# Hybrid transformer layer: gated dilated self-attention, cross-attention and MLP

A Trainium2 kernel in raw Bass, and a series of changes to it. Each change is traced through the code, then its result is given.

The kernel is written with explicit semaphores: each engine runs its own program, and fp32 operands are split into high and low f32r parts so that products keep precision. Self-attention goes through eight head pairs; `pair_steps` gives one list of events that all compute engines follow, with 16 score steps and 8 output tiles per pair, and `G` products that project the next pair's V, Q and K in between. A step's scores go to `psS[u % 2]`, the DVE takes the maximum, ScalarE the exponential, TensorE transposes the result back into `psS[u % 2]`, and ScalarE, DVE and GpSimd form `pT_all`, `pT_hi` and `pT_lo` in turn. Output tiles pass through `psO`, `o_low` and the two `y_out` slots and are stored by GpSimd's DMA queue. Counting semaphores such as `pT_all_done`, `tile_out`, `o_out`, `y_stored` and `y_free` order the reuse of every buffer; the output projection, cross-attention and MLP follow.

## The inputs

The reference program's inputs, by name, type and shape:

~~~text
x: float32 [1, 1024, 1024]
mem: float32 [1, 256, 1024]
g_mix: float32 [1024]
w_in: float32 [1024, 3080]
b_forget: float32 [8]
w_out: float32 [1024, 1024]
g_xattn: float32 [1024]
g_mem: float32 [1024]
w_xq: float32 [1024, 1024]
w_xk: float32 [1024, 1024]
w_xv: float32 [1024, 1024]
w_xo: float32 [1024, 1024]
g_mlp: float32 [1024]
w_up: float32 [1024, 4096]
w_down: float32 [4096, 1024]
g_final: float32 [1024]
~~~

## The kernel

This version passes the check below. Parts that the changes do not touch are left out, as marked.

~~~python
import math
from contextlib import ExitStack
import numpy as np
import concourse.bass as bass
from concourse import mybir
P = 128
T = 1024
D = 1024
KT = D // P
TT = T // P
HALF = 512
N_MEM = 256
MT = N_MEM // P
HEAD = 64
PAIRS = 8
STEPS = 16
X_HEADS = 4
D_FF = 4096
GROUPS = D_FF // HALF
EPS = 1e-6
NEG = -1e30
DILATIONS = ((128, 1), (512, 4), (2048, 16))
GATE_COL = 6 * PAIRS // 2 * P
KB = 1024
V_, Q_, K_, GATE_ = range(4)
PAIR_TILES = ((V_, 0), (V_, 1), (Q_, 0), (K_, 0), (Q_, 1), (K_, 1))
FIRST_TILES = ((V_, 0), (Q_, 0), (K_, 0), (GATE_, 0), (GATE_, 1), (V_, 1), (Q_, 1), (K_, 1))
PRODUCTS = 3 * KT
Q_TILES = ((0, 0), (1, 0), (0, 3), (0, 1), (1, 3), (1, 1), (0, 2), (1, 2))
N_Q_TILES = len(Q_TILES)
STEP = tuple((h, 2 * i + odd) for h, i in Q_TILES for odd in range(2))
KEY_BLOCKS = tuple(qb + 1 for _, qb in STEP)
S_BLOCKS = 15
PT_BLOCKS = 22
PT_SIZE = tuple(4 * i + 3 for _, i in Q_TILES)
def pt_start(j):
    return 0 if j % 2 == 0 else PT_BLOCKS - PT_SIZE[j]
def gaps():
    room = []
    for u in range(STEPS):
        n, n1 = KEY_BLOCKS[u], KEY_BLOCKS[(u + 1) % STEPS]
        scores = 0.24 * (1 + (n1 > 4)) + 0.11 * n1
        outputs = 0.12 * 2 * PT_SIZE[u // 2 - 1] / 2 if u % 2 and u > 2 else 0.0
        room.append(max(0.3, 1.1 + 0.3 * n - outputs) + max(0.0, 0.3 + 0.11 * n1 - scores))
    room[-1] += 2.0
    return room
def pair_steps(has_next):
    room = gaps()
    total = PRODUCTS * len(PAIR_TILES) if has_next else 0
    order = []
    done = 0
    complete = None
    for u in range(STEPS):
        if u + 1 < STEPS or has_next:
            order.append(("QK", u + 1))
        order.append(("T", u))
        if u in VT_STEPS and has_next:
            order.append(("VT", VT_STEPS.index(u)))
        if u == STEPS - 1:
            order.append(("RT", 0))
        if u == 0:
            order.append(("last", len(PAIR_TILES) - 1))
        if u > 2 and u % 2:
            order.append(("PV", u // 2 - 1))
        if complete is not None:
            order.append(("tile", complete))
            complete = None
        upto = round(total * sum(room[:u + 1]) / sum(room))
        while done < upto:
            j, r0 = divmod(done, PRODUCTS)
            r1 = min(PRODUCTS, r0 + upto - done)
            order.append(("G", j, r0, r1))
            if r1 == PRODUCTS:
                if complete is not None:
                    order.append(("tile", complete))
                complete = j
            done += r1 - r0
        if not has_next:
            if u in Y_STEPS:
                order.append(("Y", Y_STEPS.index(u)))
            if u - 1 in Y_STEPS:
                k = Y_STEPS.index(u - 1)
                for t in range(2):
                    order.append(("P", t, 3 * k, 3 * k + 3))
        if u == STEPS - 1:
            order.append(("PV", N_Q_TILES - 1))
    return order
X_STEPS = [("S", 0), ("S", 1), ("N", 0), ("S", 2), ("N", 1), ("Q",), ("N", 2),
# ... lines 89 to 94 left out
Q_LAST = ((0, 0), (1, 0), (0, 1), (1, 1))
Y_STEPS = (4, 6, 8, 9, 11, 13, 14)
Y_PRODUCTS = 3 * (PAIRS - 1)
VT_STEPS = (6, 10)
def hybrid_layer(nc, x, mem, g_mix, w_in, b_forget, w_out, g_xattn, g_mem, w_xq, w_xk, w_xv, w_xo,
                 g_mlp, w_up, w_down, g_final, ident_c, masks_c, bias_c, out):
    f32, f32r = mybir.dt.float32, mybir.dt.float32r
    ALU, ACT, AX = mybir.AluOpType, mybir.ActivationFunctionType, mybir.AxisListType
# ... lines 103 to 105 left out
    def k_rows(w):
        return w.rearrange("(k p) n -> p k n", p=P)
    w_in_k, w_out_k, w_xq_k, w_xk_k, w_xv_k, w_xo_k, w_up_k = map(
        k_rows, (w_in, w_out, w_xq, w_xk, w_xv, w_xo, w_up))
    bias_rows = nc.dram_tensor("bias_rows", (2 * PAIRS, 8, T), f32).ap()
    y_rows = nc.dram_tensor("y_rows", (PAIRS, P, T), f32).ap()
    inv_rows = nc.dram_tensor("inv_rows", (PAIRS, 2 * TT, P), f32).ap()
    base = 16 * KB + 448
    def at(name, shape, dt, kb):
        return nc.alloc_sbuf_tensor_at(name, shape, dt, offset=base + int(kb * KB))
    act_hi = at("act_hi", [P, KT, T], f32r, 0)
    act_lo = at("act_lo", [P, KT, T], f32r, 32)
    X = at("X", [P, TT, D], f32, 64)
# ... lines 119 to 141 left out
    V = [at(f"V{a}", [P, TT, 2, P], f32r, kb) for a, kb in enumerate((198, 114))]
    vT = at("vT", [P, T], f32, 126)
    pT_hi = at("pT_hi", [P, PT_BLOCKS, P], f32r, 64)
    pT_lo = at("pT_lo", [P, PT_BLOCKS, P], f32r, 75)
    pT_all = at("pT_all", [P, PT_BLOCKS, P], f32, 75)
    S = at("S", [P, S_BLOCKS * P], f32, 86)
    y_out = [at(f"y_out{i}", [HEAD, 2 * P], f32, 94 + i) for i in range(2)]
    o_low = at("o_low", [HEAD, 2 * P], f32, 206)
    inv_T = at("inv_T", [P, P], f32, 207)
# ... lines 151 to 184 left out
    with ExitStack() as ctx:
        def sem(name):
            return ctx.enter_context(nc.semaphore(name))
        psS = [ctx.enter_context(nc.psum_tensor(f"psS{i}", [P, 1024], f32)) for i in range(2)]
        psG = [ctx.enter_context(nc.psum_tensor(f"psG{i}", [P, HALF], f32)) for i in range(2)]
        psO = ctx.enter_context(nc.psum_tensor("psO", [P, 2, HALF], f32))
        psX = [psS[0][:], psS[1][:], psO[:].rearrange("p a n -> p (a n)")]
        consts_loaded = sem("consts_loaded")
        b_loaded = sem("b_loaded")
# ... lines 194 to 219 left out
        raw_gate = sem("raw_gate")
        max_gate = sem("max_gate")
        max_done = sem("max_done")
        exp_done = sem("exp_done")
        tr_done = sem("tr_done")
        pT_all_done = sem("pT_all_done")
        pT_hi_done = sem("pT_hi_done")
        pT_lo_done = sem("pT_lo_done")
        pv_done = sem("pv_done")
        o_low_out = sem("o_low_out")
        o_out = sem("o_out")
        sums_turned = sem("sums_turned")
        inv_done = sem("inv_done")
        inv_stored = sem("inv_stored")
        y_stored = sem("y_stored")
        y_free = sem("y_free")
        inv_free = sem("inv_free")
        y_loaded = [sem(f"y_loaded{i}") for i in range(4)]
        y_scaled = sem("y_scaled")
        y_hi = sem("y_hi")
        y_lo = sem("y_lo")
        n_sq = sem("n_sq")
        n_var = sem("n_var")
        n_std = sem("n_std")
        n_chain = sem("n_chain")
        n_hn = sem("n_hn")
        n_tr = sem("n_tr")
        n_hi = sem("n_hi")
        n_lo = sem("n_lo")
        sx_done = sem("sx_done")
        sx_max = sem("sx_max")
# ... lines 251 to 260 left out
        PRO_TILES = len(FIRST_TILES)
        B_TILES = PRO_TILES + 7 * len(PAIR_TILES)
        def pt_places(part, u):
            first, n, even = pt_start(u // 2), KEY_BLOCKS[u], 1 - u % 2
            return part[:, first + even:first + even + 2 * n - 1:2, :]
        def S_of(u):
            n = KEY_BLOCKS[u % STEPS]
            first = 0 if u % 2 == 0 else S_BLOCKS - n
            return S[:, first * P:(first + n) * P]
        QK_COUNT = {j: n + 1 for n, j in enumerate(j for j, (chunk, _) in enumerate(PAIR_TILES) if chunk != V_)}
        LAST = len(PAIR_TILES) - 1
        SPLIT_AT = {("T", 1): 1, ("T", 6): 2, ("T", 14): 3}
        B_BLOCKS = 3 * PAIRS
        def body_tile(p, j):
            return p * len(PAIR_TILES) + (PRO_TILES + j + 1)
        def pair_slot(par, chunk):
            return (3 * (1 - par) + chunk) % 2
        OUT_SLOTS = (3, 4, 5, 6, 0, 1, 2, 7)
        XO_SLOTS = (3, 4, 2, 1, 0, 5, 6, 7)
        X_SLOTS = (3, 4)
        MLP_SLOTS = XO_SLOTS
        OUT_STEPS = (1, 4, 7, 10)
        def raw_of(m):
            if m < 8:
                i = (0, 0, 0, 0, 1, 0, 1, 0)[m]
                return i, (1, 2, 3, 4, 1, 5, 2, 6)[m]
            return m % 2, m // 2 + (3 if m % 2 == 0 else -1)
        N_M, N_C, N_X, N_F = TT, TT + MT, 2 * TT + MT, 3 * TT + MT
        C_OUT, C_XK, C_XV, C_XQ, C_XO, C_MLP = 0, 8, 16, 24, 32, 40
        G_OUT = B_TILES
        G_XK = G_OUT + 2 * TT
        G_XV = G_XK + KT
        G_XQ = G_XV + 2 * KT
        G_PV = G_XQ + 2 * KT
        G_XO = G_PV + 2 * KT
        G_MLP = G_XO + 2 * TT
        MLP_TILES = 8 + 2 * TT
        def sums_region():
            return psS[0][0:2 * TT, HALF:HALF + P]
        def v_region(region):
            return psS[region][:, HALF:2 * HALF].rearrange("p (b h d) -> p b h d", h=2, d=HEAD)
        def out_bank(t):
            if t in (2, 3, 4, 5):
                return psS[(t - 2) // 2][:, (t % 2) * HALF:(t % 2 + 1) * HALF]
            return psG[t % 2][:]
        block = ctx.enter_context(nc.Block())
        def pair_cols(w, p, j):
            c = (p // 4) * 3 * HALF + {V_: 2, Q_: 0, K_: 1}[j] * HALF + (p % 4) * P
            return w[:, :, c:c + P]
        @block.sync
        def _(sp):
            def gain(i, dst, g):
                sp.dma_start(dst[:], g.rearrange("(a d) -> a d", a=1).to_broadcast([P, D])).then_inc(gain_loaded[i], 16)
            def raw_pair(p, j, col=None):
                src = w_in_k[:, :, bass.ds(col, P)] if col is not None else pair_cols(w_in_k, p, j)
                if not isinstance(p, int) or 3 * p + j:
                    sp.wait_ge(lo_done, p * 3 + j)
                    sp.sem_inc(raw_gate, 1)
                sp.dma_start(raw[0][:].rearrange("p (k n) -> p k n", n=P), src).then_inc(rawB, 16)
            def bias(heads, par):
                for h, head in enumerate(heads):
                    for side, dst in ((0, qb_), (1, klb)):
                        rows4 = bias_rows[bass.ds(head, 1), 4 * side:4 * side + 4, :].rearrange("o r n -> (o r) n")
                        sp.dma_start(dst[par][h][HEAD:HEAD + 4, :].bitcast(f32), rows4).then_inc(bias_loaded[par], 16)
            def raw_block(m, i, src, shape):
                sp.wait_ge(lo_done, m + (B_BLOCKS - 1))
                sp.dma_start(shape(raw[i]), src).then_inc(rawC[i], 16)
# ... lines 328 to 350 left out
            def pair_loads(it, p, par):
                static = isinstance(p, int)
                k_col, next_col = (None, None) if static else (
                    sp.snap(((p + 1) // 4) * 1024 + (p + 1) * P + HALF), sp.snap(((p + 2) // 4) * 1024 + (p + 2) * P))
                heads = [2 * p + 2 + h if static else sp.snap(p * 2 + 2 + h) for h in range(2)]
                v_col = None if static else sp.snap(next_col + 2 * HALF)
                turn = None if static else sp.snap(it + 1)
                sp.wait_ge(qk_done, p * 16 + 1)
                bias(heads, 1 - par)
# ... lines 360 to 370 left out
            def two_rows(w, half, i):
                return w[:, 2 * i:2 * i + 2, half * HALF:(half + 1) * HALF]
            def rows(r):
                return r[:].rearrange("p (k n) -> p k n", n=HALF)
            def cols(r):
                return r[:].rearrange("p (k n) -> p k n", n=P)
            def out_block(m):
                if m == 4:
                    sp.wait_ge(pv_done, PAIRS * N_Q_TILES)
                else:
                    before = max([n for n in range(m) if raw_of(n)[0] == raw_of(m)[0]], default=-1)
                    sp.wait_ge(lo_done, B_BLOCKS + before + 1)
                sp.dma_start(rows(raw[raw_of(m)[0]]), two_rows(w_out_k, m // 4, m % 4)).then_inc(rawC[raw_of(m)[0]], 16)
            def y_load(k):
                i = k % 4
                sp.wait_ge(y_stored, 16 * N_Q_TILES * (k + 1))
                sp.wait_ge(inv_stored, 16 * (k + 1))
                if k == 0:
                    sp.wait_ge(tile_done, body_tile(PAIRS - 1, -1))
                if k >= 4:
                    sp.wait_ge(y_scaled, k - 3)
                sp.dma_start(y_raw[k][:], y_rows[k]).then_inc(y_loaded[i], 16)
                for h in range(2):
                    inv = inv_rows[k, h * TT:(h + 1) * TT, :].rearrange("(a q) n -> a (q n)", a=1)
                    sp.dma_start(y_inv[i][h * HEAD:(h + 1) * HEAD, :], inv.to_broadcast([HEAD, T])).then_inc(y_loaded[i], 16)
            out_block(0)
            for k in range(PAIRS - 1):
                y_load(k)
                if k in (1, 3, 6):
                    out_block({1: 1, 3: 2, 6: 3}[k])
            out_block(5)
            out_block(4)
            y_load(PAIRS - 1)
            for t in range(TT):
                if t == 0:
                    sp.wait_ge(pv_done, PAIRS * N_Q_TILES)
                sp.dma_start(X[:, t, :], x_t[t]).then_inc(x_loaded[t], 16)
            gain(2, m_gain, g_mem)
# ... lines 409 to 418 left out
            for m in range(8):
                raw_block(C_XO + m, m % 2, two_rows(w_xo_k, m // 4, m % 4), rows)
                if m == 5:
                    sp.wait_ge(tile_done, G_XO)
                    gain(3, x_gain, g_mlp)
            with sp.Fori(0, GROUPS) as g:
                for i in range(8):
                    if i < 4:
                        raw_block(g * 8 + (C_MLP + i), i % 2, w_up_k[:, :, bass.ds(g * HALF + i * P, P)], cols)
                    else:
                        raw_block(g * 8 + (C_MLP + i), i % 2, w_down[bass.ds(g * HALF + (i - 4) * P, P), :], lambda r: r[:])
            sp.wait_ge(tile_done, G_MLP + (GROUPS - 1) * MLP_TILES + 8)
            gain(4, f_gain, g_final)
            for t in range(TT):
                sp.wait_ge(n_hn, N_F + t + 1)
                sp.dma_start(out_t[t], f_hn[t % 2][:]).then_inc(out_stored[t % 2], 16)
            for i in range(2):
                sp.wait_ge(out_stored[i], 16 * TT // 2)
        @block.gpsimd
        def _(pool):
            pool.sem_inc(y_free, 2)
            pool.sem_inc(inv_free, 1)
            def y_freed(p, u):
                pool.wait_ge(y_stored, p * (16 * N_Q_TILES) + 16 * (u + 1))
                pool.sem_inc(y_free, 1)
            def pair_pool(p, par, has_next):
                for ev in pair_steps(has_next):
                    kind, u = ev[0], ev[1]
                    if kind == "PV":
                        h, i = Q_TILES[u]
                        rows = y_rows[bass.ds(p, 1), h * HEAD:(h + 1) * HEAD, i * 2 * P:(i + 1) * 2 * P]
                        if u == N_Q_TILES - 1:
                            y_freed(p, u - 1)
                        pool.wait_ge(o_out, p * N_Q_TILES + (u + 1))
                        pool.dma_start(rows.rearrange("o d n -> (o d) n"), y_out[u % 2][:]).then_inc(y_stored, 16)
                        if u == N_Q_TILES - 1:
                            y_freed(p, u)
                    elif kind == "T":
                        pool.wait_ge(pT_hi_done, p * 16 + (u + 1))
                        nc.gpsimd.tensor_tensor(pt_places(pT_lo, u), pt_places(pT_all, u), pt_places(pT_hi, u).bitcast(f32),
                                                ALU.subtract).then_inc(pT_lo_done, 1)
                        if u >= 4 and u % 2 == 0:
                            y_freed(p, u // 2 - 2)
                    elif kind == "RT":
                        rows = inv_rows[bass.ds(p, 1), :, :]
                        pool.wait_ge(inv_done, p + 1)
                        pool.dma_start(rows.rearrange("o q n -> (o q) n"), inv_T[par * 32:par * 32 + 2 * TT, :]).then_inc(inv_stored, 16)
                        pool.wait_ge(inv_stored, p * 16 + 16)
                        pool.sem_inc(inv_free, 1)
                    elif kind == "Y":
                        y_scale(u)
            def y_scale(k):
                pool.wait_ge(y_loaded[k % 4], 48 * (k // 4 + 1))
                nc.gpsimd.tensor_tensor(y_raw[k][:], y_raw[k][:], y_inv[k % 4][:], ALU.mult).then_inc(y_scaled, 1)
            with pool.Fori(0, 3) as it:
                for par in range(2):
                    pair_pool(it * 2 + par, par, True)
            pair_pool(6, 0, True)
            pair_pool(7, 1, False)
            y_scale(PAIRS - 1)
        @block.tensor
        def _(pe):
            def split_products(dst, parts, last_inc=None):
# ... lines 482 to 487 left out
            def col_block(slot_hi, slot_lo, k):
                return slot_hi[:, k * P:(k + 1) * P], slot_lo[:, k * P:(k + 1) * P]
# ... lines 490 to 499 left out
            def scores(par, h, qb, u):
                n = (qb + 1) * P
                rows_q = slice(qb * P, (qb + 1) * P)
                for c in range(0, n, HALF):
                    dst = psS[u % 2][:, c:min(n, c + HALF)]
                    keys = slice(c, min(n, c + HALF))
                    nc.tensor.matmul(dst, qhl[par][h][:, rows_q], khh[par][h][:, keys], start=True, stop=False)
                    mm = nc.tensor.matmul(dst, qb_[par][h][:, rows_q], klb[par][h][:, keys], start=False, stop=True)
                mm.then_inc(qk_done, 1)
            def v_transposes(i, region):
                for b in range(4):
                    c = (4 * i + b) * P
                    mm = nc.tensor.transpose(psS[region][:, HALF + b * P:HALF + (b + 1) * P], vT[:, c:c + P], ident[:])
                mm.then_inc(vt_done, 1)
            def norm_tr(n, src):
# ... lines 515 to 517 left out
                for k in range(KT):
                    mm = nc.tensor.transpose(psS[n % 2][:, k * P:(k + 1) * P], src[:, k * P:(k + 1) * P], ident[:])
                mm.then_inc(n_tr, 1)
            pe.wait_ge(consts_loaded, 16)
# ... lines 522 to 544 left out
            def out_product(t, r):
                k, part = divmod(r, 3)
                tok, cs = slice(t * P, (t + 1) * P), slice((k % 2) * HALF, (k % 2 + 1) * HALF)
                hi, lo = w_hi[OUT_SLOTS[k // 2]][:, cs], w_lo[OUT_SLOTS[k // 2]][:, cs]
                a, b = ((act_hi, hi), (act_hi, lo), (act_lo, hi))[part]
                return nc.tensor.matmul(out_bank(t), a[:, k, tok], b, start=(r == 0), stop=(r == PRODUCTS - 1))
            def early_products(t, r0, r1):
                for r in range(r0, r1):
                    if t == 0 and r % 3 == 0:
                        pe.wait_ge(y_lo, r // 3 + 1)
                    if t == 0 and r % 6 == 0:
                        pe.wait_ge(lo_done, B_BLOCKS + C_OUT + r // 6 + 1)
                    if r == 0:
                        pe.wait_ge(tile_out, body_tile(PAIRS - 1, -1))
                    out_product(t, r)
            def pair_pe(p, par, has_next):
                for ev in pair_steps(has_next):
                    kind, u = ev[0], ev[1]
                    h, qb = STEP[u % STEPS]
                    if kind == "T":
                        pe.wait_ge(exp_done, p * 16 + (u + 1))
                        for b in range(qb + 1):
                            mm = nc.tensor.transpose(psS[u % 2][:, b * P:(b + 1) * P], S_of(u)[:, b * P:(b + 1) * P], ident[:])
                        mm.then_inc(tr_done, 1)
                    elif kind == "QK":
                        if u >= 2:
                            pe.wait_ge(pT_all_done, p * 16 + (u - 1))
                        if u == STEPS:
                            pe.wait_ge(tile_out, body_tile(p, 3))
                            pe.wait_ge(bias_loaded[1 - par], bias_count(p, par))
                            scores(1 - par, 0, 0, u)
                        else:
                            if u == 4:
                                pe.wait_ge(tile_out, body_tile(p, -1))
                            elif u == VT_STEPS[0] + 2 and has_next:
                                pe.wait_ge(vt_out, p * 2 + 3)
                            elif u == VT_STEPS[1] + 2 and has_next:
                                pe.wait_ge(vt_out, p * 2 + 4)
                            scores(par, h, qb, u)
                    elif kind == "RT":
                        pe.wait_ge(pT_all_done, p * 16 + 15)
                        nc.tensor.transpose(psS[0][:, HALF:HALF + P], row_sum[par][:], ident[:]).then_inc(sums_turned, 1)
                    elif kind == "P":
                        early_products(*ev[1:])
                    elif kind == "VT":
                        pe.wait_ge(tile_out, body_tile(p, u))
                        v_transposes(u, 0)
                    elif kind == "G":
                        j, r0, r1 = ev[1:]
                        chunk, half = PAIR_TILES[j]
                        if r0 == 0:
                            pe.wait_ge(tile_out, body_tile(p, j - 2))
                            if half == 0:
                                pe.wait_ge(lo_done, p * 3 + (3 + chunk + 1))
                        slot = pair_slot(par, chunk)
                        proj(j, 0, half, r0, r1, [(w_hi[slot], w_lo[slot])])
                    elif kind == "PV":
                        (h, i), first = Q_TILES[u], pt_start(u)
                        if u == 0:
                            pe.wait_ge(vt_out, p * 2 + 2)
                        pe.wait_ge(pT_lo_done, p * 16 + (2 * u + 2))
                        if u >= 2:
                            pe.wait_ge(o_out, p * N_Q_TILES + (u - 1))
                        for b in range(2 * i + 2):
                            n = 1 if b == 2 * i + 1 else 2
                            places = slice(first + 2 * b, first + 2 * b + n)
                            for part in (pT_hi, pT_lo):
                                mm = nc.tensor.matmul(psO[:, u % 2, 0:n * P], V[par][:, b, h, :],
                                                      part[:, places, :].rearrange("p b n -> p (b n)"),
                                                      start=(b == 0 and part is pT_hi), stop=(n == 1 and part is pT_lo))
                        mm.then_inc(pv_done, 1)
            def bias_count(p, par):
                if isinstance(p, int):
                    return 64 * ((p + 1) // 2 + 1)
                return (p + (2 + par)) * 32
# ... lines 620 to 647 left out
            for t in range(TT):
                if t >= 6:
                    pe.wait_ge(tile_out, G_OUT + t - 5)
                for r in range(Y_PRODUCTS if t < 6 else 0, PRODUCTS):
                    mm = out_product(t, r)
                mm.then_inc(tile_done, 1)
            def before_out(half, t):
                if t == 1:
                    for i in range(MT):
                        norm_tr(N_M + i, c_hn[i])
            def last_norm_trs(n0, hn):
                for t in (TT - 2, TT - 1):
                    norm_tr(n0 + t, hn[(n0 + t) % 2])
            residual_product(G_OUT, C_OUT, OUT_SLOTS, N_C, c_hn, (1,), before_out)
            def mem_chunk(g, slot):
                return split_products(psG[g % 2][:, 0:N_MEM],
                                      [(*col_block(w_hi[slot], w_lo[slot], k), mT_hi[:, k, :], mT_lo[:, k, :]) for k in range(KT)])
# ... lines 665 to 690 left out
            def q_tile(i, half, bank):
                tok = slice(half * HALF, (half + 1) * HALF)
                split_products(psG[bank][:], [(*col_block(w_hi[X_SLOTS[i]], w_lo[X_SLOTS[i]], k), act_hi[:, k, tok], act_lo[:, k, tok])
                                              for k in range(KT)]).then_inc(tile_done, 1)
# ... lines 695 to 716 left out
            def x_transposes(t):
                pe.wait_ge(sx_norm, t + 1)
                for b in range(2 * X_HEADS):
                    h, c = divmod(b, 2)
                    mm = nc.tensor.transpose(psX[t % 3][:, b * P:(b + 1) * P], Sx[t % 3][:, h, c * P:(c + 1) * P], ident[:])
                mm.then_inc(sx_tr, 1)
# ... lines 723 to 772 left out
        def _(act):
            def split_hi(dst, src, sem_, *waits):
                for s_, v in waits:
                    act.wait_ge(s_, v)
                nc.scalar.activation(dst, src, ACT.Copy).then_inc(sem_, 1)
            def sq(n, src, *waits):
                for s_, v in waits:
                    act.wait_ge(s_, v)
                if n:
                    act.wait_ge(n_sq, n)
                nc.scalar.activation(psO[:].rearrange("p a n -> p (a n)"), src, ACT.Square, accum_out=sum_sq[:, n % 2:n % 2 + 1]).then_inc(n_sq, 1)
            def root(n):
                i = slice(n % 2, n % 2 + 1)
                act.wait_ge(n_var, n + 1)
                nc.scalar.activation(std[:, i], var[:, i], ACT.Sqrt).then_inc(n_std, 1)
            def norm_hi(n, dst):
                act.wait_ge(n_tr, n + 1)
                nc.scalar.activation(dst, psS[n % 2][:].rearrange("p (k t) -> p k t", t=P), ACT.Copy).then_inc(n_hi, 1)
            def act_tile(t):
                return act_hi[:, :, t * P:(t + 1) * P]
# ... lines 793 to 804 left out
            def qk_hi_out(j, chunk, half, a):
                tok = slice(half * HALF, (half + 1) * HALF)
                for h in range(2):
                    src = psG[j % 2][h * HEAD:(h + 1) * HEAD, :]
                    places = (qhl[a][h][0:HEAD, tok], qb_[a][h][0:HEAD, tok]) if chunk == Q_ else \
                             (khh[a][h][0:HEAD, tok], khh[a][h][HEAD:P, tok])
                    for dst in places:
                        e = nc.scalar.activation(dst, src, ACT.Copy, scale=1.0 / math.sqrt(HEAD) if chunk == Q_ else 1.0)
                e.then_inc(qk_hi, 1)
            for j, (chunk, half) in enumerate(FIRST_TILES):
# ... lines 815 to 826 left out
            def exp_step(u, value, par):
                act.wait_ge(max_done, value)
                h, qb = STEP[u % STEPS]
                at_ = h * TT + qb
                nc.scalar.activation(S_of(u), S_of(u), ACT.Exp, bias=row_max[:, u % 2:u % 2 + 1], scale=-1.0,
                                     accum_out=row_sum[par][:, at_:at_ + 1]).then_inc(exp_done, 1)
            def v_hi(i, a, region, value):
                act.wait_ge(vt_done, value)
                nc.scalar.activation(V[a][:, 4 * i:4 * i + 4, :, 0:HEAD], v_region(region), ACT.Copy).then_inc(vt_hi, 1)
# ... lines 836 to 839 left out
            def block_hi(m, slot, value=None, i=None):
                if m is not None:
                    i, n = raw_of(m)
                    value = 16 * n
                act.wait_ge(rawC[i], value)
                nc.scalar.activation(w_hi[slot][:], raw[i][:], ACT.Copy).then_inc(hi_done, 1)
            def y_hi_out(k):
                act.wait_ge(y_scaled, k + 1)
                nc.scalar.activation(act_hi[:, k, :], y_raw[k][:], ACT.Copy).then_inc(y_hi, 1)
            def pair_act(p, par, has_next, splits):
                for ev in pair_steps(has_next):
                    kind, u = ev[0], ev[1]
                    if kind == "T":
                        n = KEY_BLOCKS[u]
                        act.wait_ge(tr_done, p * 16 + (u + 1))
                        nc.scalar.activation(pt_places(pT_all, u), psS[u % 2][:, 0:n * P].rearrange("p (b n) -> p b n", n=P),
                                             ACT.Copy).then_inc(pT_all_done, 1)
                        if u + 1 < STEPS or has_next:
                            exp_step(u + 1, p * 16 + (u + 2), par if u + 1 < STEPS else 1 - par)
                        if not has_next and u in OUT_STEPS:
                            m = OUT_STEPS.index(u)
                            block_hi(C_OUT + m, OUT_SLOTS[m])
                    elif kind == "Y":
                        y_hi_out(u)
                    elif kind == "VT":
                        v_hi(u, 1 - par, 0, p * 2 + (u + 3))
                    elif kind == "PV":
                        act.wait_ge(pv_done, p * N_Q_TILES + (u + 1))
                        if u:
                            act.wait_ge(o_out, p * N_Q_TILES + u)
                        nc.scalar.activation(o_low[:], psO[HEAD:P, u % 2, 0:2 * P], ACT.Copy).then_inc(o_low_out, 1)
                    elif kind == "last":
                        act.wait_ge(tile_done, body_tile(p, -1))
                        qk_hi_out(LAST, *PAIR_TILES[LAST], par)
                    elif kind == "tile" and PAIR_TILES[u][0] != V_ and u != LAST:
                        act.wait_ge(tile_done, body_tile(p, u))
                        qk_hi_out(u, *PAIR_TILES[u], 1 - par)
                    ahead = SPLIT_AT.get((kind, u))
                    if ahead and has_next and (splits or ahead < 3):
                        act.wait_ge(tile_done, body_tile(p, {1: -1, 2: 1, 3: 4}[ahead]))
                        split_hi(w_hi[pair_slot(par, ahead)][:], raw[0][:], hi_done, (rawB, p * 48 + 16 * (ahead + 2)))
            with act.Fori(0, 3) as it:
                for par in range(2):
                    pair_act(it * 2 + par, par, True, True)
# ... lines 884 to 905 left out
            def last_norm_his(n0):
                for t in (TT - 2, TT - 1):
                    norm_hi(n0 + t, act_tile(t))
            def extra_c(t):
                if t in (2, 3):
                    block_hi(C_XK + t - 2, X_SLOTS[t - 2])
            residual_norm_act(G_OUT, N_C, extra_c, TT - 1)
            def xk_his(c):
                for i in range(2):
                    act.wait_ge(tile_done, c * 2 + (G_XK + i + 1))
                    block_hi(None, X_SLOTS[i], c * 16 + 16 * raw_of(C_XK + 2 + i)[1], i)
# ... lines 917 to 968 left out
            def extra_x(t):
                if t in (1, 2, 3, 4):
                    block_hi(C_MLP + t - 1, MLP_SLOTS[t - 1])
# ... lines 972 to 1000 left out
        def _(dve):
            def lo_part(dst, src, hi, sem_):
                nc.vector.tensor_tensor(dst, src, hi.bitcast(f32), ALU.subtract).then_inc(sem_, 1)
            def norm_var(n):
                i = slice(n % 2, n % 2 + 1)
                dve.wait_ge(n_sq, n + 1)
                nc.vector.tensor_scalar(var[:, i], sum_sq[:, i], 1.0 / D, EPS, ALU.mult, ALU.add).then_inc(n_var, 1)
# ... lines 1008 to 1021 left out
            def norm_lo(n, dst_lo, dst_hi):
                dve.wait_ge(n_hi, n + 1)
                lo_part(dst_lo, psS[n % 2][:].rearrange("p (k t) -> p k t", t=P), dst_hi, n_lo)
            def act_tile(a, t):
                return a[:, :, t * P:(t + 1) * P]
            def block_lo(n, slot, src, places=None):
                dve.wait_ge(hi_done, n + 1)
                hi, lo = places or (w_hi[slot], w_lo[slot])
                lo_part(lo[:], src[:], hi[:], lo_done)
            def later_lo(m, slot):
                block_lo(B_BLOCKS + m, slot, raw[raw_of(m)[0]])
            def tile_rest(j, chunk, half, a, hi_count):
                tok = slice(half * HALF, (half + 1) * HALF)
                if chunk == V_:
                    nc.vector.tensor_copy(vT[:, tok], psG[j % 2][:]).then_inc(tile_out, 1)
                else:
                    dve.wait_ge(qk_hi, hi_count)
                    for h in range(2):
                        src = psG[j % 2][h * HEAD:(h + 1) * HEAD, :]
                        if chunk == Q_:
                            e = nc.vector.scalar_tensor_tensor(qhl[a][h][HEAD:P, tok], src, 1.0 / math.sqrt(HEAD),
                                                               qhl[a][h][0:HEAD, tok].bitcast(f32), ALU.mult, ALU.subtract)
                        else:
                            e = nc.vector.tensor_tensor(klb[a][h][0:HEAD, tok], src, khh[a][h][0:HEAD, tok].bitcast(f32),
                                                        ALU.subtract)
                    e.then_inc(tile_out, 1)
            nc.vector.memset(gate_raw[:], 0.0).then_inc(gate_zeroed, 1)
            for t in range(TT + 2):
# ... lines 1050 to 1059 left out
                if t in (4, 5, 6):
                    i = t - 4
                    block_lo(i, i, (raw[0], *raw_first)[i], first_k if i == 2 else None)
                if t == TT:
                    dve.wait_ge(tile_done, 1)
# ... lines 1065 to 1067 left out
            def v_lo(i, a, region, value):
                dve.wait_ge(vt_hi, value)
                bs = slice(4 * i, 4 * i + 4)
                lo_part(V[a][:, bs, :, HEAD:P], v_region(region), V[a][:, bs, :, 0:HEAD], vt_out)
# ... lines 1072 to 1074 left out
            for j, (chunk, half) in enumerate(FIRST_TILES):
# ... lines 1076 to 1080 left out
                if chunk == GATE_:
                    nc.vector.tensor_scalar(gate_z[:, half * HALF:(half + 1) * HALF], psG[j % 2][0:8, :], b_col[:], None,
                                            ALU.add).then_inc(tile_out, 1)
                else:
                    tile_rest(j, chunk, half, 0, {1: 1, 2: 2, 6: 3, 7: 4}.get(j))
                if j == 6:
# ... lines 1087 to 1102 left out
            def max_step(u, value):
                n = KEY_BLOCKS[u % STEPS] * P
                dve.wait_ge(qk_done, value)
                dve.sem_inc(max_gate, 1)
                nc.vector.tensor_tensor_reduce(out=S_of(u), in0=psS[u % 2][:, 0:n], in1=mask[:, T - n:T], scale=-1.0,
                                               scalar=3.0e38, op0=ALU.add, op1=ALU.min,
                                               accum_out=row_max[:, u % 2:u % 2 + 1]).then_inc(max_done, 1)
# ... lines 1110 to 1113 left out
            dve.wait_ge(cum_stored, 64)
            def y_split(k):
                dve.wait_ge(y_hi, k + 1)
                lo_part(act_lo[:, k, :], y_raw[k][:], act_hi[:, k, :], y_lo)
            def pair_dve(it, p, par, has_next, splits):
                for ev in pair_steps(has_next):
                    kind, u = ev[0], ev[1]
                    h, qb = STEP[u % STEPS]
                    if kind == "QK":
                        if u == STEPS and splits and par == 1:
                            dve.wait_ge(mask_loaded, it * 16 + 32)
                        max_step(u, p * 16 + (u + 1))
                    elif kind == "PV":
                        dve.wait_ge(o_low_out, p * N_Q_TILES + (u + 1))
                        dve.wait_ge(y_free, p * N_Q_TILES + (u + 1))
                        for odd in range(2):
                            at_ = slice((1 - odd) * P, (2 - odd) * P)
                            e = nc.vector.tensor_tensor(y_out[u % 2][:, odd * P:(odd + 1) * P], psO[0:HEAD, u % 2, at_],
                                                        o_low[:, at_], ALU.add)
                        e.then_inc(o_out, 1)
                    elif kind == "RT":
                        dve.wait_ge(sums_turned, p + 1)
                        dve.wait_ge(inv_free, p + 1)
                        nc.vector.reciprocal(inv_T[par * 32:par * 32 + 2 * TT, :], sums_region()).then_inc(inv_done, 1)
                    elif kind == "tile":
                        chunk, half = PAIR_TILES[u]
                        dve.wait_ge(tile_done, body_tile(p, u))
                        if u != LAST:
                            tile_rest(u, chunk, half, 1 - par, p * 4 + (4 + QK_COUNT.get(u, 0)))
                    elif kind == "Y":
                        y_split(u)
                    elif kind == "last":
                        dve.wait_ge(tile_done, body_tile(p, -1))
                        tile_rest(LAST, *PAIR_TILES[LAST], par, p * 4 + 4)
                    elif kind == "VT":
                        v_lo(u, 1 - par, 0, p * 2 + (u + 3))
                    elif kind == "T":
                        n = KEY_BLOCKS[u]
                        dve.wait_ge(pT_all_done, p * 16 + (u + 1))
                        nc.vector.tensor_copy(pt_places(pT_hi, u), pt_places(pT_all, u)).then_inc(pT_hi_done, 1)
                        if not has_next and u in OUT_STEPS:
                            m = OUT_STEPS.index(u)
                            later_lo(C_OUT + m, OUT_SLOTS[m])
                    ahead = SPLIT_AT.get((kind, u))
                    if ahead and has_next and (splits or ahead < 3):
                        block_lo(p * 3 + (3 + ahead), pair_slot(par, ahead), raw[0])
            with dve.Fori(0, 3) as it:
                for par in range(2):
                    pair_dve(it, it * 2 + par, par, True, True)
            pair_dve(3, 6, 0, True, False)
            pair_dve(3, 7, 1, False, False)
            def add_residual(g, t, half):
                dve.wait_ge(tile_done, g + 1)
                cs = slice(half * HALF, (half + 1) * HALF)
                src = out_bank(t) if g < G_OUT + TT else psG[g % 2][:]
                nc.vector.tensor_tensor(X[:, t, cs], X[:, t, cs], src, ALU.add).then_inc(tile_out, 1)
            y_split(PAIRS - 1)
# ... lines 1171 to 1195 left out
            def last_norm_los(n0):
                for t in (TT - 2, TT - 1):
                    norm_lo(n0 + t, act_tile(act_lo, t), act_tile(act_hi, t))
            def extra_c(t):
                if t in (2, 3):
                    later_lo(C_XK + t - 2, X_SLOTS[t - 2])
# ... lines 1202 to 1215 left out
            def xv_out(c, i, last):
                block_lo(c * 2 + (B_BLOCKS + C_XV + 2 + i), X_SLOTS[i], raw[i])
                if not last:
                    dve.wait_ge(tile_done, c * 4 + (G_XV + 2 * i + 2))
                    nc.vector.tensor_copy(vxT[:, 1 - i, :], psG[1 - i][:, 0:N_MEM]).then_inc(tile_out, 1)
                dve.wait_ge(tile_done, c * 4 + (G_XV + 2 * i + (2 if last else 3)))
                nc.vector.tensor_copy(vx[:, :, bass.ds(c * 256 + i * P, P)],
                                      psO[:, i, 0:N_MEM].rearrange("p (b d) -> p b d", d=P)).then_inc(tile_out, 1)
# ... lines 1224 to 1230 left out
            def q_out(n, chunk, half, bank):
                dve.wait_ge(tile_done, n + (G_XQ + 1))
                nc.vector.tensor_scalar(qx[:, bass.ds(chunk, 1), half * HALF:(half + 1) * HALF].rearrange("p o n -> p (o n)"),
                                        psG[bank][:], 1.0 / math.sqrt(D // X_HEADS), None, ALU.mult).then_inc(tile_out, 1)
# ... lines 1235 to 1279 left out
            def extra_x(t):
                if t in (1, 2, 3, 4):
                    later_lo(C_MLP + t - 1, MLP_SLOTS[t - 1])
# ... lines 1283 to 1308 left out
            def final_norm(t):
                norm_var(N_F + t)
                if t:
                    final_scale(t - 1)
            def final_scale(t):
                n = N_F + t
                if t >= 2:
                    dve.wait_ge(out_stored[n % 2], 16 * (t // 2))
                norm_scale(n, X[:, t, :], f_hn[n % 2], f_gain, (gain_loaded[4], 16))
# ... lines 1318 to 1322 left out
_INS = ["x", "mem", "g_mix", "w_in", "b_forget", "w_out", "g_xattn", "g_mem", "w_xq", "w_xk", "w_xv", "w_xo",
# ... lines 1324 to 1336 left out
def kernel(**inputs):
# ... lines 1338 to 1341 left out
    for name in _INS:
        a = np.ascontiguousarray(inputs[name])
        arrays[f"in_{name}_dram"] = a
        args.append(nc.dram_tensor(f"in_{name}_dram", a.shape, mybir.dt.from_np(a.dtype), kind="ExternalInput").ap())
    for name, a in _shape_constants().items():
        arrays[f"const_{name}_dram"] = a
        args.append(nc.dram_tensor(f"const_{name}_dram", a.shape, mybir.dt.from_np(a.dtype), kind="ExternalInput").ap())
    args.append(nc.dram_tensor("out_0_dram", (1, T, D), mybir.dt.float32, kind="ExternalOutput").ap())
# ... lines 1350 to 1353 left out
~~~

## The check

Each version is built for the chip and then run in the instruction-level simulator with its race detector on. The run must end, and the outputs must be finite and agree with the reference within bounds. A version can fail by a data race (a PSUM bank conflict among them), a semaphore race, a deadlock, NaN or inf, wrong values, a read of memory that it has not written, or a refusal by the build. The simulator fills memory that was never written with NaN and refuses most reads of bytes that still belong to an earlier tile.

## Change 1, to the kernel above

~~~diff
--- before.py
+++ after.py
@@ -568,7 +568,7 @@
                         mm.then_inc(tr_done, 1)
                     elif kind == "QK":
                         if u >= 2:
-                            pe.wait_ge(pT_all_done, p * 16 + (u - 1))
+                            pe.wait_ge(pT_lo_done, p * 16 + (u - 1))
                         if u == STEPS:
                             pe.wait_ge(tile_out, body_tile(p, 3))
                             pe.wait_ge(bias_loaded[1 - par], bias_count(p, par))
@@ -582,7 +582,7 @@
                                 pe.wait_ge(vt_out, p * 2 + 4)
                             scores(par, h, qb, u)
                     elif kind == "RT":
-                        pe.wait_ge(pT_all_done, p * 16 + 15)
+                        pe.wait_ge(pT_lo_done, p * 16 + 15)
                         nc.tensor.transpose(psS[0][:, HALF:HALF + P], row_sum[par][:], ident[:]).then_inc(sums_turned, 1)
                     elif kind == "P":
                         early_products(*ev[1:])
~~~

The change makes the TensorE waits before the score matmuls and the `RT` transpose count `pT_lo_done` in place of `pT_all_done`. Two things are to be checked: whether `pT_lo_done` at the awaited value implies that ScalarE has finished reading `psS[u % 2]`, and whether GpSimd can always reach that subtraction without needing TensorE work queued behind the wait.

At step u - 2 ScalarE copies `psS[u % 2]` into `pT_all` and raises `pT_all_done`. The DVE's copy into `pT_hi` follows `dve.wait_ge(pT_all_done, p * 16 + (u + 1))`, and GpSimd's subtraction follows `pool.wait_ge(pT_hi_done, p * 16 + (u + 1))`. Each counter rises once per T event, 16 per pair. So `pT_lo_done` at p * 16 + (u - 1) means that step u - 2 has passed all three, ScalarE's read included. The `RT` value, p * 16 + 15, covers step 14, the pair's last step in `psS[0]`.

`QK` u opens list iteration u - 1; `T` u - 2 lies in iteration u - 2. Ahead of that subtraction GpSimd has older events, whose TensorE halves precede `QK` u, and waits on stores already issued. In the last pair it also has `y_scale`, which waits for rows of earlier pairs. At step 14 the ScalarE and DVE copies come before their weight splits, so the wait for tile 4 cannot hold them. No circle forms.

Verdict: it passes the check.

Result: the version passed the check.

## Change 2, to the kernel above

~~~diff
--- before.py
+++ after.py
@@ -40,15 +40,14 @@
     for u in range(STEPS):
         n, n1 = KEY_BLOCKS[u], KEY_BLOCKS[(u + 1) % STEPS]
         scores = 0.24 * (1 + (n1 > 4)) + 0.11 * n1
-        outputs = 0.12 * 2 * PT_SIZE[u // 2 - 1] / 2 if u % 2 and u > 2 else 0.0
+        outputs = 0.12 * 2 * PT_SIZE[u // 2 - 1] / 2 if u % 2 == 0 and u else 0.0
         room.append(max(0.3, 1.1 + 0.3 * n - outputs) + max(0.0, 0.3 + 0.11 * n1 - scores))
-    room[-1] += 2.0
     return room
 def pair_steps(has_next):
     room = gaps()
     total = PRODUCTS * len(PAIR_TILES) if has_next else 0
     order = []
-    done = 0
+    done = early = 0
     complete = None
     for u in range(STEPS):
         if u + 1 < STEPS or has_next:
~~~

The change moves the `outputs` deduction in `gaps` to even steps, drops the extra room on the last step and adds an unused variable, which redistributes the `G` products over a pair's steps. Two things are to be checked: whether every `tile` event still precedes the `VT` and `QK` events that need its `tile_out`, and whether the `SPLIT_AT` splits still fit the order in which `G` uses `w_hi` and `w_lo`.

`total` is 144 products. The new `room` values sum to 32.56, and `upto` becomes 6, 14, 19, 27, 39, 55, 57, 67, 77, 93, 94, 105, 112, 125, 131, 144. Tiles end at multiples of 24, so tiles 0 to 5 finish in steps 3, 5, 8, 11, 13 and 15, and the `tile` events of 0 to 4 come in steps 4, 6, 9, 12 and 14. `VT` 0 in step 6 needs tile 0 and `VT` 1 in step 10 needs tile 1. `QK` 16 in step 15 needs tile 3 from step 12. Tile 5 goes to the next pair's `last`, ahead of its `QK` 4.

The Q split at `T` 1 and the K split at `T` 6 precede their first products in steps 5 and 8. K shares V's slot, and V's tiles end in step 5. The next V takes Q's slot at `T` 14, after tile 4 ended in step 13. Tiles 2 to 5 start in steps 5, 8, 11 and 13, each after the `tile` event that frees its `psG` bank. The variable `early` is never read.

Verdict: it passes the check.

Result: the version passed the check.

## Change 3, to the kernel above

~~~diff
--- before.py
+++ after.py
@@ -569,6 +569,7 @@
                     elif kind == "QK":
                         if u >= 2:
                             pe.wait_ge(pT_all_done, p * 16 + (u - 1))
+                            pe.wait_ge(pT_hi_done, p * 16 + (u - 1))
                         if u == STEPS:
                             pe.wait_ge(tile_out, body_tile(p, 3))
                             pe.wait_ge(bias_loaded[1 - par], bias_count(p, par))
@@ -583,6 +584,7 @@
                             scores(par, h, qb, u)
                     elif kind == "RT":
                         pe.wait_ge(pT_all_done, p * 16 + 15)
+                        pe.wait_ge(pT_hi_done, p * 16 + 15)
                         nc.tensor.transpose(psS[0][:, HALF:HALF + P], row_sum[par][:], ident[:]).then_inc(sums_turned, 1)
                     elif kind == "P":
                         early_products(*ev[1:])
~~~

The change adds a TensorE wait on `pT_hi_done` beside the existing `pT_all_done` wait, before the score matmuls and the `RT` transpose. Two things are to be checked: whether the DVE can reach each awaited `pT_hi` copy without needing TensorE work queued behind the new wait, and whether `pT_hi_done` rises once per `T` event so that its thresholds match across pairs.

The awaited copy is `T` u - 2, in iteration u - 2 of the event list, and `QK` u opens iteration u - 1. Ahead of that copy the DVE runs `max_step` for step u - 1, fed by the `QK` u - 1 matmuls of the same iteration, and events of iterations up to u - 3. Their TensorE halves all stand before `QK` u on TensorE's queue. The DVE's `PV` k wait on `y_free` is filled by GpSimd at `T` 2k for k of 2 or more, and for tiles 0 and 1 by the previous pair or, in pair 0, by the starting `pool.sem_inc(y_free, 2)`. At step 14 the copy precedes `block_lo`, so the split's wait for tile 4 does not hold it back.

`pT_hi_done` is raised only by `nc.vector.tensor_copy(pt_places(pT_hi, u), pt_places(pT_all, u)).then_inc(pT_hi_done, 1)`, once for each of a pair's 16 T events. After p pairs it is p * 16, and p * 16 + (u - 1) adds the copies of steps 0 to u - 2. `QK` 16 and `RT` both ask for step 14. The old waits remain, so no order is lost.

Verdict: it passes the check.

Result: the version passed the check.

## Change 4, on top of change 3

~~~diff
--- before.py
+++ after.py
@@ -231,9 +231,7 @@
         sums_turned = sem("sums_turned")
         inv_done = sem("inv_done")
         inv_stored = sem("inv_stored")
-        y_stored = sem("y_stored")
-        y_free = sem("y_free")
-        inv_free = sem("inv_free")
+        y_stored = [sem(f"y_stored{i}") for i in range(2)]
         y_loaded = [sem(f"y_loaded{i}") for i in range(4)]
         y_scaled = sem("y_scaled")
         y_hi = sem("y_hi")
@@ -383,8 +381,9 @@
                 sp.dma_start(rows(raw[raw_of(m)[0]]), two_rows(w_out_k, m // 4, m % 4)).then_inc(rawC[raw_of(m)[0]], 16)
             def y_load(k):
                 i = k % 4
-                sp.wait_ge(y_stored, 16 * N_Q_TILES * (k + 1))
-                sp.wait_ge(inv_stored, 16 * (k + 1))
+                for odd in range(2):
+                    sp.wait_ge(y_stored[odd], 8 * N_Q_TILES * (k + 1) + 16)
+                sp.wait_ge(inv_stored, 16 * (k + 1) + 16)
                 if k == 0:
                     sp.wait_ge(tile_done, body_tile(PAIRS - 1, -1))
                 if k >= 4:
@@ -436,35 +435,26 @@
                 sp.wait_ge(out_stored[i], 16 * TT // 2)
         @block.gpsimd
         def _(pool):
-            pool.sem_inc(y_free, 2)
-            pool.sem_inc(inv_free, 1)
-            def y_freed(p, u):
-                pool.wait_ge(y_stored, p * (16 * N_Q_TILES) + 16 * (u + 1))
-                pool.sem_inc(y_free, 1)
+            for odd in range(2):
+                pool.sem_inc(y_stored[odd], 16)
+            pool.sem_inc(inv_stored, 16)
             def pair_pool(p, par, has_next):
                 for ev in pair_steps(has_next):
                     kind, u = ev[0], ev[1]
                     if kind == "PV":
                         h, i = Q_TILES[u]
                         rows = y_rows[bass.ds(p, 1), h * HEAD:(h + 1) * HEAD, i * 2 * P:(i + 1) * 2 * P]
-                        if u == N_Q_TILES - 1:
-                            y_freed(p, u - 1)
                         pool.wait_ge(o_out, p * N_Q_TILES + (u + 1))
-                        pool.dma_start(rows.rearrange("o d n -> (o d) n"), y_out[u % 2][:]).then_inc(y_stored, 16)
-                        if u == N_Q_TILES - 1:
-                            y_freed(p, u)
+                        pool.dma_start(rows.rearrange("o d n -> (o d) n"), y_out[u % 2][:]).then_inc(y_stored[u % 2], 16)
                     elif kind == "T":
+                        pool.wait_ge(pT_all_done, p * 16 + (u + 1))
                         pool.wait_ge(pT_hi_done, p * 16 + (u + 1))
                         nc.gpsimd.tensor_tensor(pt_places(pT_lo, u), pt_places(pT_all, u), pt_places(pT_hi, u).bitcast(f32),
                                                 ALU.subtract).then_inc(pT_lo_done, 1)
-                        if u >= 4 and u % 2 == 0:
-                            y_freed(p, u // 2 - 2)
                     elif kind == "RT":
                         rows = inv_rows[bass.ds(p, 1), :, :]
                         pool.wait_ge(inv_done, p + 1)
                         pool.dma_start(rows.rearrange("o q n -> (o q) n"), inv_T[par * 32:par * 32 + 2 * TT, :]).then_inc(inv_stored, 16)
-                        pool.wait_ge(inv_stored, p * 16 + 16)
-                        pool.sem_inc(inv_free, 1)
                     elif kind == "Y":
                         y_scale(u)
             def y_scale(k):
@@ -867,8 +857,6 @@
                         v_hi(u, 1 - par, 0, p * 2 + (u + 3))
                     elif kind == "PV":
                         act.wait_ge(pv_done, p * N_Q_TILES + (u + 1))
-                        if u:
-                            act.wait_ge(o_out, p * N_Q_TILES + u)
                         nc.scalar.activation(o_low[:], psO[HEAD:P, u % 2, 0:2 * P], ACT.Copy).then_inc(o_low_out, 1)
                     elif kind == "last":
                         act.wait_ge(tile_done, body_tile(p, -1))
@@ -1127,7 +1115,7 @@
                         max_step(u, p * 16 + (u + 1))
                     elif kind == "PV":
                         dve.wait_ge(o_low_out, p * N_Q_TILES + (u + 1))
-                        dve.wait_ge(y_free, p * N_Q_TILES + (u + 1))
+                        dve.wait_ge(y_stored[u % 2], p * (8 * N_Q_TILES) + 16 * (u // 2 + 1))
                         for odd in range(2):
                             at_ = slice((1 - odd) * P, (2 - odd) * P)
                             e = nc.vector.tensor_tensor(y_out[u % 2][:, odd * P:(odd + 1) * P], psO[0:HEAD, u % 2, at_],
@@ -1135,7 +1123,7 @@
                         e.then_inc(o_out, 1)
                     elif kind == "RT":
                         dve.wait_ge(sums_turned, p + 1)
-                        dve.wait_ge(inv_free, p + 1)
+                        dve.wait_ge(inv_stored, p * 16 + 16)
                         nc.vector.reciprocal(inv_T[par * 32:par * 32 + 2 * TT, :], sums_region()).then_inc(inv_done, 1)
                     elif kind == "tile":
                         chunk, half = PAIR_TILES[u]
@@ -1151,8 +1139,9 @@
                         v_lo(u, 1 - par, 0, p * 2 + (u + 3))
                     elif kind == "T":
                         n = KEY_BLOCKS[u]
-                        dve.wait_ge(pT_all_done, p * 16 + (u + 1))
-                        nc.vector.tensor_copy(pt_places(pT_hi, u), pt_places(pT_all, u)).then_inc(pT_hi_done, 1)
+                        dve.wait_ge(tr_done, p * 16 + (u + 1))
+                        nc.vector.tensor_copy(pt_places(pT_hi, u), psS[u % 2][:, 0:n * P].rearrange("p (b n) -> p b n", n=P)
+                                              ).then_inc(pT_hi_done, 1)
                         if not has_next and u in OUT_STEPS:
                             m = OUT_STEPS.index(u)
                             later_lo(C_OUT + m, OUT_SLOTS[m])
~~~

The change replaces `y_free` and `inv_free` with direct waits on a split `y_stored` and on `inv_stored`, drops ScalarE's `o_out` wait, and copies `pT_hi` straight from `psS`. Two things are to be checked: whether every DVE read of `o_low` is ordered before ScalarE's next write of it, and whether the offset `y_stored` thresholds let `y_out` be rewritten only after its previous store has landed.

ScalarE writes `o_low` at `PV` u and the DVE's adds read it. For tiles 1 to 6 an `exp_step` lies between, and its `max_done` wait names a DVE maximum queued after the previous adds. Between `PV` 6 and `PV` 7 ScalarE waits only on TensorE, whose `pe.wait_ge(o_out, p * N_Q_TILES + (u - 1))` covers tile 5. Tile 6's read is left unordered.

`y_stored[u % 2]` starts at 16, and 4p + u // 2 stores from that slot precede tile u. The DVE's threshold, 64p + 16 * (u // 2 + 1), needs all of them landed, so `y_out` is safe.

Step 0 breaks before tile 7 is reached. There ScalarE's copy into `pT_all` and the DVE's copy into `pT_hi` both read columns 0 to 127 of `psS[0]` on all partitions. Each waits only for `tr_done` at p * 16 + 1, and neither waits for the other. The Trainium skill (PSUM — Partial Sum Buffer) states that two engines reading one bank and quadrant together collide and mostly get wrong data.

Verdict: it fails with a data race.

Result: the version failed with a data race.

~~~text
PsumBankConflict: PSUM bank conflict (core 0): DVE READ(psS0) and the earlier Activation READ(psS0) both use PSUM bank 0, partitions 0-31, and nothing orders them: the earlier instruction is Activation instruction #48 and engine DVE is only synchronized with Activation instructions through #47. Two engines may not access one 2048-byte PSUM bank within the same 32-partition quadrant at the same time, reads included and whether or not their bytes overlap (here partitions 0-127 on Activation and 0-127 on DVE): the bank is one single-ported RAM per partition and the hardware does not arbitrate. On trn2 the NEFF runs to completion and NRT reports TRAINIUM_NC_ERROR_TYPE_PSUM_COLLISION (NRT_EXEC_COMPLETED_WITH_ERR, code 1004), a colliding read can return corrupted data and a colliding Activation or DVE write is mostly dropped; measured for every pairing of a PE write, an Activation read or write and a DVE read or write in one block, clean across quadrants and across banks. Order the two with a semaphore wait, or put them on different banks. (neuron-cc's scheduler fences such pairs, in a pass concourse does not run; Tile serializes the accesses to each PSUM bank.)
[cut]
~~~

## Change 5, to the kernel above

~~~diff
--- before.py
+++ after.py
@@ -452,6 +452,7 @@
                         pool.wait_ge(o_out, p * N_Q_TILES + (u + 1))
                         pool.dma_start(rows.rearrange("o d n -> (o d) n"), y_out[u % 2][:]).then_inc(y_stored, 16)
                         if u == N_Q_TILES - 1:
+                            y_freed(p, u - 1)
                             y_freed(p, u)
                     elif kind == "T":
                         pool.wait_ge(pT_hi_done, p * 16 + (u + 1))
~~~

The change adds a second `y_freed(p, u - 1)` call after a pair's last store is issued, so `y_free` rises nine times per pair. Two things are to be checked: whether each DVE write of `y_out` stays ordered after the earlier store from that slot as the `y_free` count grows, and whether the repeated `y_stored` wait is unambiguous with the last store in flight.

`y_free` starts at 2 and now gains 9 per pair, while the DVE's thresholds grow by 8. Pair 1's tile 1 asks for 10, which the repeated call supplies before pair 0's store 7 is known to have landed. The DVE also waits for `o_low_out`, which follows `pv_done` and so `pe.wait_ge(pT_lo_done, p * 16 + (2 * u + 2))`. That is GpSimd's subtraction of step 2u + 1. On GpSimd's queue it stands behind `y_freed(p, u - 2)`, called at `T` 2u, and for tiles 0 and 1 behind the previous pair's waits for stores 6 and 7. The slot's earlier store has therefore landed whatever `y_free` counts.

The first `y_freed(p, u - 1)` with u = 7 waits for 128p + 112 before store 7 is issued. Store 5 was cleared at 128p + 96, so only store 6 can reach that value. The repeated wait follows on the same queue and already holds; no increment of store 7 can be what meets it. `y_freed(p, u)` then needs all 16 of store 7.

Verdict: it passes the check.

Result: the version passed the check.
